# A change to a kernel

A Trainium2 kernel in Tile for eight cores. Each change is traced through the code before it is run; then its result is given, and at the end why.

## The inputs

From the reference program:

~~~python
D_MODEL = 1024
BATCH = 1
SEQ = 1024
DEPTH = 2
N_MIXERS = 2
N_HEADS = 16
HEAD_DIM = D_MODEL // N_HEADS
Q_BLOCK = 128
SSM_GROUP = 16
N_GROUPS = D_MODEL // SSM_GROUP
SSM_STATE = 64
D_FF = 4 * D_MODEL
DT_MIN = 0.001
DT_MAX = 0.1
EPS = 1e-6
N_ATTN_LAYERS = (DEPTH + 1) // 2
N_SSM_LAYERS = DEPTH // 2
kernel_name = "fox_s5_interleaved_hybrid"
_drawn_inputs = setup_float32
def setup_float32(seed: int = 0) -> dict:
    key = jax.random.key(0)
    ks = jax.random.split(key, 20)
    D, H, G, P, C = D_MODEL, N_HEADS, N_GROUPS, SSM_STATE, SSM_GROUP
    nA, nS = N_ATTN_LAYERS, N_SSM_LAYERS
    nrm = jax.random.normal
    x = nrm(ks[0], (BATCH, SEQ, D), jnp.float32)
    norm_mix_g = 1.0 + 0.02 * nrm(ks[1], (DEPTH, D), jnp.float32)
    norm_mlp_g = 1.0 + 0.02 * nrm(ks[2], (DEPTH, D), jnp.float32)
    attn_w_in = nrm(ks[3], (nA, D, 3 * D + H), jnp.float32) * D ** -0.5
    attn_b_f = jax.random.uniform(ks[4], (nA, H), jnp.float32, 1.0, 6.0)
    attn_q_g = 1.0 + 0.02 * nrm(ks[5], (nA, HEAD_DIM), jnp.float32)
    attn_k_g = 1.0 + 0.02 * nrm(ks[6], (nA, HEAD_DIM), jnp.float32)
    attn_w_out = nrm(ks[7], (nA, D, D), jnp.float32) * D ** -0.5
    ssm_w_in = nrm(ks[8], (nS, D, D), jnp.float32) * D ** -0.5
    ssm_a_re = -0.5 * (1.0 + 0.02 * nrm(ks[9], (nS, G, P), jnp.float32))
    ssm_a_im = jnp.broadcast_to(jnp.pi * jnp.arange(P, dtype=jnp.float32), (nS, G, P))
    ssm_b_re = nrm(ks[10], (nS, G, P, C), jnp.float32) * (2.0 * C) ** -0.5
    ssm_b_im = nrm(ks[11], (nS, G, P, C), jnp.float32) * (2.0 * C) ** -0.5
    ssm_c_re = nrm(ks[12], (nS, G, C, P), jnp.float32) * (2.0 * P) ** -0.5
    ssm_c_im = nrm(ks[13], (nS, G, C, P), jnp.float32) * (2.0 * P) ** -0.5
    ssm_log_dt = jax.random.uniform(ks[14], (nS, G), jnp.float32,
                                    math.log(DT_MIN), math.log(DT_MAX))
    ssm_d = nrm(ks[15], (nS, D), jnp.float32)
    ssm_w_glu = nrm(ks[16], (nS, D, 2 * D), jnp.float32) * D ** -0.5
    mlp_w1 = nrm(ks[17], (DEPTH, D, D_FF), jnp.float32) * D ** -0.5
    mlp_w2 = nrm(ks[18], (DEPTH, D_FF, D), jnp.float32) * D_FF ** -0.5
    return {"x": x, "norm_mix_g": norm_mix_g, "norm_mlp_g": norm_mlp_g,
            "attn_w_in": attn_w_in, "attn_b_f": attn_b_f, "attn_q_g": attn_q_g,
            "attn_k_g": attn_k_g, "attn_w_out": attn_w_out,
            "ssm_w_in": ssm_w_in, "ssm_a_re": ssm_a_re, "ssm_a_im": ssm_a_im,
            "ssm_b_re": ssm_b_re, "ssm_b_im": ssm_b_im, "ssm_c_re": ssm_c_re,
            "ssm_c_im": ssm_c_im, "ssm_log_dt": ssm_log_dt, "ssm_d": ssm_d,
            "ssm_w_glu": ssm_w_glu, "mlp_w1": mlp_w1, "mlp_w2": mlp_w2}
def setup_float32(seed=0):
    import zlib
    import numpy as np
    out = dict(_drawn_inputs(seed))
    spreads = {}
    factors = {'norm_mix_g': 4.603,
     'attn_q_g': 8.0,
     'attn_k_g': 8.0,
     'ssm_a_re': 64.0,
     'ssm_a_im': 27.104,
     'ssm_b_re': 35.448,
     'ssm_b_im': 38.448,
     'ssm_c_re': 37.176,
     'ssm_c_im': 39.352,
     'ssm_log_dt': 33.6,
     'norm_mlp_g': 6.731}
    for name, (base, spread) in spreads.items():
        noise = np.random.default_rng([zlib.crc32(name.encode()), seed]).standard_normal(out[name].shape)
        drawn = base * np.exp(spread * noise) if base else spread * noise
        out[name] = __import__('jax').numpy.asarray(drawn.astype(out[name].dtype))
    for name, factor in factors.items():
        out[name] = (out[name] * factor).astype(out[name].dtype)
    return out
def setup_inputs():
    return {k: jnp.asarray(v).astype(jnp.bfloat16) for k, v in setup_float32(0).items()}
~~~

## The kernel

This version passes the check below. Parts that the changes do not touch are left out, as marked.

~~~python
import math
import concourse.bass as bass
from concourse import mybir
from concourse.masks import make_identity
ALL = [list(range(8))]
F32 = mybir.dt.float32
BF = mybir.dt.bfloat16
FP16 = mybir.dt.float16
ACT = mybir.ActivationFunctionType
OP = mybir.AluOpType
AX = mybir.AxisListType
CORES = ("core_a", "core_b", "hbm")
P = 128
D = 1024
S = 1024
KT = 8
HD = 64
L = 16
NCH = S // L
EPS = 1e-6
TWO_PI = 2.0 * math.pi
C1 = 6.28125
C2 = TWO_PI - 6.28125
MAGIC = 12582912.0
PI_CLAMP = 3.1415925
MASK = -1.0e30
def input_shard_spec():
    return {
        "attn_b_f": (None, CORES),
        "ssm_a_re": (None, CORES, None),
        "ssm_a_im": (None, CORES, None),
        "ssm_b_re": (None, CORES, None, None),
        "ssm_b_im": (None, CORES, None, None),
        "ssm_c_re": (None, CORES, None, None),
        "ssm_c_im": (None, CORES, None, None),
        "ssm_log_dt": (None, CORES),
        "ssm_d": (None, CORES),
        "mlp_w1": (None, None, CORES),
    }
def kernel(tc, ins, outs):
    nc = tc.nc
    V, A, T, G = nc.vector, nc.scalar, nc.tensor, nc.gpsimd
    out = outs[0]
    from contextlib import ExitStack
    with ExitStack() as st:
        st.enter_context(tc.manual_schedule())
        cst = st.enter_context(tc.tile_pool(name="cst", bufs=1))
        wp = st.enter_context(tc.tile_pool(name="wp", bufs=1))
        wk = st.enter_context(tc.tile_pool(name="wk", bufs=2))
        big = st.enter_context(tc.tile_pool(name="big", bufs=1))
        at_st = ExitStack()
        at = at_st.enter_context(tc.tile_pool(name="at", bufs=1))
        ps_st = ExitStack()
        psp = ps_st.enter_context(tc.tile_pool(name="psp", bufs=2, space=bass.MemoryType.PSUM))
        def pt2(dt=F32):
            return psp.tile([P, 1024 if dt == F32 else 2048], dt, tag="c", name="psc")
        def pta(dt=F32):
            return psp.tile([P, 512 if dt == F32 else 1024], dt, tag="a", name="psa")
        def ptb(dt=F32):
            return psp.tile([P, 512 if dt == F32 else 1024], dt, tag="b", name="psb")
        wz = cst.tile([P, 512], BF, name="wz")
        G.memset(wz[:], 0.0)
        def warm(n, bank, cols=512):
            t = bank()
            for _ in range(n):
                T.matmul(t[:, 0:cols], lhsT=wz[:, 0:P], rhs=wz[:, 0:cols], start=True, stop=True)
        pid = nc.sync.partition_id()
        xts = [None] * 8
        def load_x(i0, m, tag):
            t = big.tile([P, m, D], BF, name=f"x{i0}", tag=tag)
            nc.sync.dma_start(out=t[:], in_=ins["x"][0, i0 * P:(i0 + m) * P, :].rearrange("(m p) d -> p m d", p=P))
            for j in range(m):
                xts[i0 + j] = t[:, j, :]
        win = ins["attn_w_in"][0].rearrange("(k p) c -> p k c", p=P)
        wq = at.tile([P, KT, 386], BF, name="wq")
        gm = cst.tile([P, 2, KT], BF, name="gm")
        gl = cst.tile([P, 2, KT], BF, name="gl")
        qkg = cst.tile([P, 2], BF, name="qkg")
        bfb = cst.tile([P, 2], BF, name="bfb")
        with nc.allow_non_contiguous_dma(reason="small parameters"):
            load_x(0, 1, "aR0")
            nc.scalar.dma_start(out=gm[:], in_=ins["norm_mix_g"].rearrange("l (k p) -> p l k", p=P))
            load_x(1, 1, "aR1")
            nc.sync.dma_start(out=wq[:, :, 384:386], in_=win[:, :, bass.ds(pid * 2 + 3 * D, 2)])
            load_x(2, 2, "gat0")
            load_x(4, 2, "gat1")
            load_x(6, 2, "gat2")
            for s in range(3):
                nc.sync.dma_start(
                    out=wq[:, :, s * P:(s + 1) * P], in_=win[:, :, bass.ds(pid * P + s * D, P)]
                )
        pa_ = cst.tile([P, 3, 4], BF, name="pa_")
        Bb = cst.tile([P, 2, 4, 16], BF, name="Bb")
        Cn = cst.tile([P, 2, 2, 64], BF, name="Cn")
        dv = cst.tile([P, 1], BF, name="dv")
        with nc.allow_non_contiguous_dma(reason="small parameters"):
            nc.sync.dma_start(out=gl[:], in_=ins["norm_mlp_g"].rearrange("l (k p) -> p l k", p=P))
            for g2 in range(2):
                hs = slice(g2 * 64, g2 * 64 + 64)
                nc.sync.dma_start(out=pa_[hs, 0, :], in_=ins["ssm_a_re"][0].rearrange("(q g) p -> g p q", g=2)[g2])
                nc.sync.dma_start(out=pa_[hs, 1, :], in_=ins["ssm_a_im"][0].rearrange("(q g) p -> g p q", g=2)[g2])
                nc.sync.dma_start(out=pa_[hs, 2, :],
                                    in_=ins["ssm_log_dt"][0].rearrange("(q g) -> g q", g=2)[g2].partition_broadcast(64))
                for ri, nm_ in enumerate(("ssm_b_re", "ssm_b_im")):
                    nc.sync.dma_start(out=Bb[hs, ri], in_=ins[nm_][0].rearrange("(q g) p c -> g p q c", g=2)[g2])
            for ri, nm_ in enumerate(("ssm_c_re", "ssm_c_im")):
                for dup in range(2):
                    nc.sync.dma_start(out=Cn[:, ri, dup, :], in_=ins[nm_][0].rearrange("g c p -> (g c) p"))
            nc.sync.dma_start(out=dv[:], in_=ins["ssm_d"].rearrange("o d -> d o"))
        xo = big.tile([P, D], BF, name="xo", tag="res", bufs=3)
        nc.sync.dma_start(out=xo[:], in_=ins["x"][0, bass.ds(pid * P, P), :])
        def load16(src, name, after=None):
            t = wp.tile([P, 8, D], BF, name=name, tag="w16", bufs=5)
            if after is not None:
                G.tensor_copy(t[0:1, 0, 0:1], after[0:1].rearrange("p a b c -> p (a b c)")[:, 0:1] if len(after.shape) == 4
                              else after[0:1, 0, 0:1])
            nc.sync.dma_start(out=t[:], in_=src)
            return t
        def rows(w):
            return w.rearrange("(k p) c -> p k c", p=P)
        wo = load16(rows(ins["attn_w_out"][0]), "wo")
        def load_w1(l, after=None):
            t = wp.tile([P, KT, 512], BF, name=f"w1_{l}", tag="w1")
            if after is not None:
                G.tensor_copy(t[0:1, 0, 0:1], after[0:1, 0, 0:1])
            nc.sync.dma_start(out=t[:], in_=rows(ins["mlp_w1"][l]))
            return t
        w2v = [ins["mlp_w2"][l].rearrange("(r f p) c -> p f r c", p=P, f=4) for l in range(2)]
        w1 = [load_w1(0), None]
        w2 = [[load16(w2v[0][:, f], f"w2_0_{f}") for f in range(4)], []]
        idf = cst.tile([P, P], F32, name="idf")
        make_identity(nc, idf[:])
        idb = cst.tile([P, P], BF, name="idb")
        V.tensor_copy(idb[:], idf[:])
        idh = cst.tile([P, P], FP16, name="idh")
        V.tensor_copy(idh[:], idf[:])
        mhalf = cst.tile([P, 8], F32, name="mhalf")
        G.memset(mhalf[:], -0.5)
        one1 = cst.tile([P, 1], F32, name="one1")
        G.memset(one1[:], 1.0)
        with nc.allow_non_contiguous_dma(reason="small parameters"):
            G.dma_start(out=bfb[:], in_=ins["attn_b_f"][0].partition_broadcast(P))
            for hh in range(2):
                G.dma_start(out=qkg[hh * 64:hh * 64 + 64, 0:1], in_=ins["attn_q_g"].rearrange("o d -> d o"))
                G.dma_start(out=qkg[hh * 64:hh * 64 + 64, 1:2], in_=ins["attn_k_g"].rearrange("o d -> d o"))
        tri = cst.tile([P, P], F32, name="tri")
        G.memset(tri[:], 1.0)
        G.affine_select(out=tri[:], in_=tri[:], compare_op=OP.is_ge, fill=0.0, base=0,
                        pattern=[[1, P]], channel_multiplier=-1)
        ones = cst.tile([P, P], F32, name="ones")
        G.memset(ones[:], 1.0)
        mkq = cst.tile([P, P], BF, name="mkq")
        G.memset(mkq[:], 0.0)
        G.affine_select(out=mkq[:], in_=mkq[:], compare_op=OP.is_ge, fill=MASK, base=0,
                        pattern=[[-1, P]], channel_multiplier=1)
        qT = [at.tile([66, S], FP16, name="qT0"), at.tile([P, S], FP16, name="qT1")]
        kT = [at.tile([66, S], FP16, name="kT0"), at.tile([P, S], FP16, name="kT1")]
        AR = [slice(64, 66), slice(0, 2)]
        A0 = [slice(64, 65), slice(0, 1)]
        G.memset(qT[1][0:64, :], 0.0)
        G.memset(kT[1][0:64, :], 0.0)
# ... lines 162 to 164 left out
        bm = cst.tile([P, 4, 32], F32, name="bm")
        G.memset(bm[:], 1.0)
        G.affine_select(out=bm[:], in_=bm[:], compare_op=OP.is_ge, fill=0.0, base=0,
                        pattern=[[-32, 4], [0, 32]], channel_multiplier=1)
        G.affine_select(out=bm[:], in_=bm[:], compare_op=OP.is_ge, fill=0.0, base=31,
                        pattern=[[32, 4], [0, 32]], channel_multiplier=-1)
        bmf = bm[:].rearrange("p a b -> p (a b)")
        NA = (L + 1) * 4
        NR = 4 * NCH
        io = cst.tile([P, L + 1], F32, name="io")
        G.iota(io[:], pattern=[[1, L + 1]], base=0, channel_multiplier=0, allow_small_or_imprecise_dtypes=True)
        ion = cst.tile([P, NCH], F32, name="ion")
        G.iota(ion[:], pattern=[[1, NCH]], base=0, channel_multiplier=0, allow_small_or_imprecise_dtypes=True)
        gmf = cst.tile([P, 2, KT], F32, name="gmf")
        glf = cst.tile([P, 2, KT], F32, name="glf")
        scv = cst.tile([P, 2], F32, name="scv")
        vv = at.tile([P, 8, 2, HD + 1], BF, name="vv")
        G.memset(vv[:, :, :, HD:HD + 1], 1.0)
        ka = at.tile([P, 8, 2, 2], FP16, name="ka")
        snd = big.tile([P, 8, P], BF, name="snd", tag="snd")
        hT = [at.tile([P, KT, P], FP16, name=f"hT{i}") for i in range(8)]
        fb = at.tile([P, 8, 2], F32, name="fb")
        ss8 = at.tile([P, 8], F32, name="ss8")
        pf = ptb()
        V.tensor_copy(gmf[:], gm[:])
        def fmm(i):
            for k in range(KT):
                T.matmul(pf[:, 2 * i:2 * i + 2], lhsT=hT[i][:, k, :], rhs=wq[:, k, 384:386], start=k == 0, stop=k == KT - 1)
        for i in range(8):
            tp = pta(BF)
            for k in range(KT):
                T.transpose(tp[:, k * P:(k + 1) * P], xts[i][:, k * P:(k + 1) * P], idb[:])
            V.tensor_tensor(out=hT[i][:], in0=tp[:].rearrange("p (k t) -> p k t", k=KT),
                            in1=gmf[:, 0].unsqueeze(2).to_broadcast([P, KT, P]), op=OP.mult)
            junk = wk.tile([P, D], BF, name="junk", bufs=1)
            A.activation(out=junk[:], in_=xts[i], func=ACT.Square, accum_out=ss8[:, i:i + 1])
            if i >= 1:
                fmm(i - 1)
            if i in (3, 5):
                warm(2, pt2)
            elif i >= 6:
                warm(3, pt2)
        V.tensor_scalar(out=scv[:, 0:1], in0=qkg[:, 0:1], scalar1=0.125, scalar2=None, op0=OP.mult)
        V.tensor_copy(scv[:, 1:2], qkg[:, 1:2])
        ms8 = at.tile([P, 8], F32, name="ms8")
        G.tensor_scalar(out=ms8[:], in0=ss8[:], scalar1=1.0 / D, scalar2=EPS, op0=OP.mult, op1=OP.add)
        ep8 = at.tile([P, 8], F32, name="ep8")
        G.tensor_scalar(out=ep8[:], in0=ms8[:], scalar1=EPS, scalar2=None, op0=OP.mult)
        r8 = at.tile([P, 8], F32, name="r8")
        G.tensor_tensor(out=r8[:], in0=ms8[:], in1=mhalf[:], op=OP.pow)
        def rstd(ss, n, m, name):
            t = wk.tile([P, m], F32, name=name + "a", tag="rs_a%d" % m)
            G.tensor_scalar(out=t[:], in0=ss, scalar1=1.0 / n, scalar2=EPS, op0=OP.mult, op1=OP.add)
            r = wk.tile([P, m], F32, name=name + "b", tag="rs_b%d" % m)
            G.tensor_tensor(out=r[:], in0=t[:], in1=mhalf[:, 0:m], op=OP.pow)
            return r
        sc = {}
        def sm(name, n=4):
            sc[name] = cst.tile([P, n], F32, name="s_" + name)
            return sc[name][:]
        def tt(o, a, b, op):
            V.tensor_tensor(out=o, in0=a, in1=b, op=op)
        def ts(o, a, s1, op0, s2=None, op1=OP.bypass):
            if s2 is None:
                V.tensor_scalar(out=o, in0=a, scalar1=s1, scalar2=None, op0=op0)
            else:
                V.tensor_scalar(out=o, in0=a, scalar1=s1, scalar2=s2, op0=op0, op1=op1)
        def stt(o, a, s, b, op0, op1):
            V.scalar_tensor_tensor(out=o, in0=a, scalar=s, in1=b, op0=op0, op1=op1)
        def gtt(o, a, b, op):
            G.tensor_tensor(out=o, in0=a, in1=b, op=op)
        def gts(o, a, s1, op0, s2=None, op1=OP.bypass):
            if s2 is None:
                G.tensor_scalar(out=o, in0=a, scalar1=s1, scalar2=None, op0=op0)
            else:
                G.tensor_scalar(out=o, in0=a, scalar1=s1, scalar2=s2, op0=op0, op1=op1)
        def reduce_angle(o, a, tmp):
            gts(tmp, a, 1.0 / TWO_PI, OP.mult, MAGIC, OP.add)
            gts(tmp, tmp, -MAGIC, OP.add)
            gts(o, tmp, -C1, OP.mult)
            gtt(o, o, a, OP.add)
            gts(tmp, tmp, -C2, OP.mult)
            gtt(o, o, tmp, OP.add)
            gts(o, o, PI_CLAMP, OP.min, -PI_CLAMP, OP.max)
        ang = cst.tile([P, NA + NR], F32, name="ang")
        angt = cst.tile([P, NA + NR], F32, name="angt")
        angr = cst.tile([P, NA + NR], F32, name="angr")
        mg = cst.tile([P, L + 1, 4], F32, name="mg")
        rx = cst.tile([P, L + 1, 4], F32, name="rx")
        mone = cst.tile([P, 4], F32, name="mone")
# ... lines 255 to 257 left out
        def prep_a():
            G.memset(mone[:], -1.0)
            G.tensor_copy(are, pa_[:, 0, :])
            G.tensor_copy(aim, pa_[:, 1, :])
            A.activation(out=dt, in_=pa_[:, 2, :], func=ACT.Exp)
            gtt(t1, are, are, OP.mult)
            gtt(t2, aim, aim, OP.mult)
            gtt(den, t1, t2, OP.add)
            gtt(rden, den, mone[:], OP.pow)
            gtt(xx, dt, are, OP.mult)
            gtt(th, dt, aim, OP.mult)
            A.activation(out=tnh, in_=xx, func=ACT.Tanh, scale=0.5)
            gtt(rx[:], io[:].unsqueeze(2).to_broadcast([P, L + 1, 4]), xx.unsqueeze(1).to_broadcast([P, L + 1, 4]), OP.mult)
            A.activation(out=mg[:], in_=rx[:], func=ACT.Exp)
            reduce_angle(thr, th, tmp4)
            gts(phi, thr, float(L), OP.mult)
            reduce_angle(phr, phi, tmp4)
            gts(t1, tnh, -1.0, OP.mult, 1.0, OP.add)
            gtt(t2, t1, mone[:], OP.pow)
            gts(em1, tnh, 2.0, OP.mult)
            gtt(em1, em1, t2, OP.mult)
            gts(mag, em1, 1.0, OP.add)
            gtt(ang[:, 0:NA].rearrange("p (r q) -> p r q", q=4), io[:].unsqueeze(2).to_broadcast([P, L + 1, 4]),
                thr.unsqueeze(1).to_broadcast([P, L + 1, 4]), OP.mult)
            gtt(ang[:, NA:].rearrange("p (q n) -> p q n", q=4), phr.unsqueeze(2).to_broadcast([P, 4, NCH]),
                ion[:].unsqueeze(1).to_broadcast([P, 4, NCH]), OP.mult)
            reduce_angle(angr[:], ang[:], angt[:])
        qkvs, r4s, qns = {}, {}, {}
        def proj(i):
            pq = pt2() if i % 2 == 0 else ptb()
            qkvs[i] = pq
            for k in range(KT):
                T.matmul(pq[:, 0:384], lhsT=hT[i][:, k, :], rhs=wq[:, k, 0:384], start=k == 0, stop=k == KT - 1)
            sq = at.tile([P, 4, HD], F32, name="sq", bufs=2)
            A.activation(out=sq[:], in_=pq[:, 0:256].rearrange("p (a d) -> p a d", a=4), func=ACT.Square)
            s4 = wk.tile([P, 4], F32, name="s4")
            V.tensor_reduce(out=s4[:], in_=sq[:], axis=AX.X, op=OP.add)
            t4 = wk.tile([P, 4], F32, name="t4")
            G.tensor_scalar(out=t4[:], in0=s4[:], scalar1=1.0 / HD, scalar2=ep8[:, i:i + 1], op0=OP.mult, op1=OP.add)
            r4 = wk.tile([P, 4], F32, name="r4")
            G.tensor_tensor(out=r4[:], in0=t4[:], in1=mhalf[:, 0:4], op=OP.pow)
            r4s[i] = r4
            A.activation(out=vv[:, i, :, 0:HD], in_=pq[:, 256:384].rearrange("p (a d) -> p a d", a=2), func=ACT.Copy,
                         scale=r8[:, i:i + 1])
        def norm(i):
            qn = at.tile([P, 4, HD], FP16, name="qn", bufs=4)
            qns[i] = qn
            V.tensor_tensor(out=qn[:], in0=qkvs[i][:, 0:256].rearrange("p (a d) -> p a d", a=4),
                            in1=r4s[i][:].unsqueeze(2).to_broadcast([P, 4, HD]), op=OP.mult)
        def qkt(g):
            pk = pta(FP16)
            for a in range(2):
                for j in range(2):
                    T.transpose(pk[:, (2 * a + j) * P:(2 * a + j + 1) * P],
                                qns[2 * g + j][:, 2 * a:2 * a + 2, :].rearrange("p a d -> p (a d)"), idh[:])
            tsl = slice(2 * g * P, (2 * g + 2) * P)
            for a, dst in ((0, qT), (1, kT)):
                for hh in range(2):
                    rw = slice(64 * hh, 64 * hh + 64)
                    src = pk[rw, 256 * a:256 * a + 256]
                    V.tensor_scalar(out=dst[hh][rw, tsl], in0=src, scalar1=scv[rw, a:a + 1], scalar2=None,
                                    op0=OP.mult)
        lf = at.tile([P, 2, 8], F32, name="lf")
        accp = at.tile([P, 2, 9], F32, name="accp")
        gate_na = []
        def gate1():
            V.tensor_tensor(out=fb[:], in0=pf[:, 0:16].rearrange("p (i h) -> p i h", h=2),
                            in1=r8[:].unsqueeze(2).to_broadcast([P, 8, 2]), op=OP.mult)
            V.tensor_tensor(out=fb[:], in0=fb[:], in1=bfb[:].unsqueeze(1).to_broadcast([P, 8, 2]), op=OP.add)
            na = at.tile([P, 8, 2], F32, name="na")
            V.scalar_tensor_tensor(out=na[:], in0=fb[:], scalar=-1.0, in1=fb[:], op0=OP.mult, op1=OP.min)
            A.activation(out=na[:], in_=na[:], func=ACT.Exp)
            gate_na.append(na)
        def gate1b():
            na = gate_na[0]
            A.activation(out=na[:], in_=na[:], func=ACT.Ln, bias=one1[:])
            V.scalar_tensor_tensor(out=lf[:].rearrange("p h i -> p i h"), in0=fb[:], scalar=0.0, in1=na[:], op0=OP.min,
                                   op1=OP.subtract)
            V.memset(accp[:, :, 0:1], 0.0)
            for hh in range(2):
                V.tensor_tensor_scan(out=accp[:, hh, 1:9], data0=ones[:, 0:8], data1=lf[:, hh, :], initial=0.0,
                                     op0=OP.mult, op1=OP.add)
        def gate2():
            pc = pta()
            pcv = pc[:, 0:16].rearrange("p (h i) -> p h i", h=2)
            T.matmul(pcv, lhsT=tri[:], rhs=lf[:], start=True, stop=False)
            T.matmul(pcv, lhsT=ones[:], rhs=accp[:, :, 0:8], start=False, stop=True)
            pci = pc[:, 0:16].rearrange("p (h i) -> p i h", h=2)
            V.tensor_scalar(out=ka[:, :, :, 0], in0=pci, scalar1=-1.0 / 64, scalar2=None, op0=OP.mult)
            V.scalar_tensor_tensor(out=ka[:, :, :, 1], in0=ka[:, :, :, 0], scalar=-64.0, in1=pci, op0=OP.mult,
                                   op1=OP.subtract)
        def gate3(hh):
                pk = pta(FP16)
                for i in range(8):
                    T.transpose(pk[AR[hh], i * P:(i + 1) * P], ka[:, i, hh, :], idh[:])
                A.copy(kT[hh][AR[hh], :], pk[AR[hh], :])
        s1s, Ps, sums, pos = {}, {}, {}, {}
        ORDER = (0, 1, 2, 3, 7, 6, 5, 4)
        def scores(u):
# ... lines 357 to 366 left out
            nm = wk.tile([P, 1], F32, name="nm", bufs=4)
            V.tensor_reduce(out=nm[:], in_=s1[:, 0:n], axis=AX.X, op=OP.max, negate=True)
            s1s[u] = (s1, nm, n)
        def expo(u):
            s1, nm, n = s1s.pop(u)
            Pm = at.tile([P, S], BF, name="Pm", bufs=3)
            A.activation(out=Pm[:, 0:n], in_=s1[:, 0:n], func=ACT.Exp, bias=nm[:])
            Ps[u] = Pm
        def ptrans(u):
            i, hh = ORDER[u // 2], u % 2
            tp = pta(BF)
            for j in range(i + 1):
                T.transpose(tp[:, j * P:(j + 1) * P], Ps[u][:, j * P:(j + 1) * P], idb[:])
            PT = at.tile([P, S], BF, name="PT", bufs=3)
            (V.tensor_copy if hh == 0 or u == 15 else A.copy)(PT[:, 0:(i + 1) * P], tp[:, 0:(i + 1) * P])
            Ps[u] = PT
        def pv(u):
            i, hh = ORDER[u // 2], u % 2
            if hh == 0:
                pos[i] = ptb()
            po = pos[i]
            for j in range(i + 1):
                T.matmul(po[:, hh * 65:(hh + 1) * 65], lhsT=Ps[u][:, j * P:(j + 1) * P], rhs=vv[:, j, hh, :],
                         start=j == 0, stop=j == i)
            if hh == 1:
                pov = po[:, 0:130].rearrange("p (h d) -> p h d", h=2)
                rec = wk.tile([P, 2, 1], F32, name="rec")
                V.reciprocal(out=rec[:], in_=pov[:, :, HD:HD + 1])
                on = wk.tile([P, 2, HD], BF, name="on")
                V.tensor_tensor(out=on[:], in0=pov[:, :, 0:HD], in1=rec[:].to_broadcast([P, 2, HD]), op=OP.mult)
                sums[i] = on
        def otr(t):
            i = ORDER[t]
            pot = ptb(BF)
            T.transpose(pot[:, 0:P], sums[i][:].rearrange("p h d -> p (h d)"), idb[:])
            A.copy(snd[:, i, :], pot[:, 0:P])
        def step(s):
            if s < 16:
                scores(s)
            if 0 <= s - 2 < 16:
                ptrans(s - 2)
            if s < 16:
                expo(s)
            if 0 <= s - 3 < 16:
                pv(s - 3)
            if s >= 5 and s % 2 == 1 and (s - 5) // 2 < 8:
                otr((s - 5) // 2)
        proj(0)
        fmm(7)
        gate1()
        proj(1)
        norm(0)
        proj(2)
        gate1b()
        norm(1)
        proj(3)
        gate2()
        qkt(0)
        norm(2)
        proj(4)
        gate3(0)
        norm(3)
        proj(5)
        gate3(1)
        qkt(1)
        norm(4)
        proj(6)
        norm(5)
        step(0)
        proj(7)
        step(1)
        qkt(2)
        norm(6)
        step(2)
        norm(7)
        step(3)
        qkt(3)
        for s in range(4, 7):
            step(s)
        prep_a()
        for s in range(7, 20):
            step(s)
        def alltoall(dst, src):
            with tc.collective(replica_groups=ALL, shared_outs=[dst], sems=1) as cc:
                (recv,) = cc.sems
                inc = cc.remote_dma_broadcast_einops(dst, src, remote_sem=recv, rearrange="R p S t -> S p R t")
                cc.wait_inc(recv, inc, acquire=[dst])
        oT = big.tile([P, 8, P], BF, name="oT", tag="za")
        alltoall(oT[:], snd[:])
        V.tensor_copy(glf[:], gl[:])
        warm(4, pt2)
        ps_st.close()
        ps8 = st.enter_context(tc.tile_pool(name="ps8", bufs=8, space=bass.MemoryType.PSUM))
        def pb(dt=F32):
            return ps8.tile([P, 512 if dt == F32 else 1024], dt, tag="p", name="psb")
        at_st.close()
        sp = st.enter_context(tc.tile_pool(name="sp", bufs=1, reuse_waits="tile"))
        sn = sp.tile([P, NA + NR], F32, name="sn")
        cs = sp.tile([P, NA + NR], F32, name="cs")
        c1m = sp.tile([P, NA + NR], F32, name="c1m")
        A.activation(out=cs[:], in_=angr[:], func=ACT.Sin, scale=0.5)
        A.activation(out=sn[:], in_=angr[:], func=ACT.Sin)
        def tquarter(src, g, q, name):
            dst = big.tile([P, 2, P], BF, name=name, tag=f"xT{q}")
            tp = pb(BF)
            for k in range(2):
                c0 = (2 * q + k) * P
                T.transpose(tp[:, k * P:(k + 1) * P], src[:, c0:c0 + P], idb[:])
            V.tensor_tensor(out=dst[:], in0=tp[:, 0:2 * P].rearrange("p (k t) -> p k t", k=2),
                            in1=g[:, 2 * q:2 * q + 2].unsqueeze(2).to_broadcast([P, 2, P]), op=OP.mult)
            return dst
        def mlp_in(l, quarter, xin):
# ... lines 479 to 484 left out
            gat = [big.tile([P, 8, 2, P], BF, name=f"gat{l}_{q}", tag=f"gat{q}") for q in range(4)]
            with tc.collective(replica_groups=ALL, shared_outs=[g[:] for g in gat], sems=4) as cc:
                for q in range(4):
                    inc = cc.remote_dma_broadcast_einops(gat[q][:], xT[q][:], remote_sem=cc.sems[q],
                                                         repeat="R p k t -> S p R k t")
                    cc.wait_inc(cc.sems[q], inc, acquire=[gat[q][:]])
            junk = wk.tile([P, D], BF, name="junk", bufs=1)
            ss = wk.tile([P, 1], F32, name="ssm")
            A.activation(out=junk[:], in_=xin[:], func=ACT.Square, accum_out=ss[:])
            ms = wk.tile([P, 1], F32, name="msm")
            V.tensor_scalar(out=ms[:], in0=ss[:], scalar1=1.0 / D, scalar2=EPS, op0=OP.mult, op1=OP.add)
            r2 = wk.tile([P, 1], F32, name="r2m")
            V.reciprocal(out=r2[:], in_=ms[:])
            return gat, r2
        def mlp1(l, gat, between=None):
# ... lines 500 to 503 left out
            def mm(f, c, k):
                T.matmul(accs[f][c], lhsT=w1[l][:, k, f * P:(f + 1) * P],
                         rhs=gat[k // 2][:, 4 * c:4 * c + 4, k % 2, :], start=k == 0, stop=k == KT - 1)
# ... lines 507 to 510 left out
            aT = big.tile([P, 4, S], BF, name=f"aT{l}", tag="aT")
            aR = [big.tile([P, 8, P], BF, name=f"aR{l}_{f}", tag=f"aR{f}") for f in range(4)]
            for f in range(4):
                for c in range(2):
                    for k in range(4, 8):
                        mm(f, c, k)
                    rl = wk.tile([P, 512], BF, name="rl", bufs=4)
# ... lines 518 to 521 left out
            with tc.collective(replica_groups=ALL, shared_outs=[a[:] for a in aR], sems=4) as cc:
                for f in range(4):
                    inc = cc.remote_dma_broadcast_einops(
                        aR[f][:], aT[:, f, :].rearrange("p (s t) -> p s t", s=8), remote_sem=cc.sems[f],
                        rearrange="R p S t -> S p R t")
                    cc.wait_inc(cc.sems[f], inc, acquire=[aR[f][:]])
            return aR
        def mlp2(l, aR, ps, c0, c1, f):
            for rr in range(8):
                T.matmul(ps, lhsT=aR[f][:, rr, :], rhs=w2[l][f][:, rr, c0:c1],
                         start=f == 0 and rr == 0, stop=f == 3 and rr == 7)
        x2 = big.tile([P, D], BF, name="x2", tag="res", bufs=3)
        x3 = big.tile([P, D], BF, name="x3", tag="res", bufs=3)
        def quarter0(q):
            cw = slice(256 * q, 256 * q + 256)
            pq = pb()[:, 0:256]
            for k in range(KT):
                T.matmul(pq, lhsT=oT[:, k, :], rhs=wo[:, k, cw], start=k == 0, stop=k == KT - 1)
            V.tensor_tensor(out=x2[:, cw], in0=pq, in1=xo[:, cw], op=OP.add)
        gat0, r20 = mlp_in(0, quarter0, x2)
# ... lines 542 to 545 left out
        PW = sp.tile([P, 2, L + 1, 4], F32, name="PW")
# ... lines 547 to 559 left out
        sB = sp.tile([P, 2, 4, 16], F32, name="sB")
        u1 = sp.tile([P, 4, 16], F32, name="u1")
        u2 = sp.tile([P, 4, 16], F32, name="u2")
# ... lines 563 to 569 left out
        Zz = [sp.tile([P, L, 4, 32], BF, name=f"Zz{ri}") for ri in range(2)]
        Cw = [sp.tile([P, L, 4, 32], BF, name=f"Cw{ri}") for ri in range(2)]
        for t in Zz + Cw:
            G.memset(t[:], 0.0)
        q1 = sp.tile([P, L, 4, 16], F32, name="q1", tag="q1")
        q2 = sp.tile([P, L, 4, 16], F32, name="q2", tag="q2")
        def cplx(dst, pw0, src, conj_sign):
            pw = lambda ri: PW[:, ri, pw0:pw0 + L, :].unsqueeze(3).to_broadcast([P, L, 4, 16])
            sb = lambda ri: src[:, ri].unsqueeze(1).to_broadcast([P, L, 4, 16])
# ... lines 579 to 594 left out
        aR0 = mlp1(0, gat0)
# ... lines 596 to 598 left out
        Cp = sp.tile([P, 2, 4, 16], F32, name="Cp")
        Cz = sp.tile([P, 2, 4, 32], BF, name="Cz")
# ... lines 601 to 610 left out
        RC = cs[:, NA:]
        RS = sn[:, NA:]
        dec = sp.tile([P, 2, 4, NCH], F32, name="dec")
# ... lines 614 to 616 left out
        ZT = sp.tile([P, 2, L, P], BF, name="ZT")
        def ztr(ri):
            for b in range(2):
                tp = pb(BF)
                for j in range(8):
                    T.transpose(tp[:, j * P:(j + 1) * P], Zz[ri][:, b * 8 + j].rearrange("p q c -> p (q c)"), idb[:])
                A.copy(ZT[:, ri, b * 8:(b + 1) * 8, :],
                       tp[:].rearrange("p (j m) -> p j m", j=8))
# ... lines 625 to 629 left out
        def x3_quarter(q):
            cw = slice(q * 256, q * 256 + 256)
            V.scalar_tensor_tensor(out=x3[:, cw], in0=pm[q // 2][:, (q % 2) * 256:(q % 2) * 256 + 256],
                                   scalar=r20[:], in1=x2[:, cw], op0=OP.mult, op1=OP.add)
# ... lines 634 to 644 left out
        junk = wk.tile([P, D], BF, name="junk", bufs=1)
        ss3 = wk.tile([P, 1], F32, name="ss3")
        A.activation(out=junk[:], in_=x3[:], func=ACT.Square, accum_out=ss3[:])
        r3 = rstd(ss3[:], D, 1, "r3")
        dg = sp.tile([P, P], F32, name="dg")
        G.tensor_scalar(out=dg[:], in0=idf[:], scalar1=r3[:], scalar2=None, op0=OP.mult)
        pu = [pb(), pb()]
        def umm(s_):
            for k in range(KT):
                T.matmul(pu[s_ // 4][:, (s_ % 4) * P:(s_ % 4 + 1) * P], lhsT=wi[:, k, s_ * P:(s_ + 1) * P],
                         rhs=x3T[k // 2][:, k % 2, :], start=k == 0, stop=k == KT - 1)
# ... lines 656 to 659 left out
        rb = sp.tile([P, P], F32, name="rb")
# ... lines 661 to 663 left out
        us = big.tile([P, 8, P], BF, name="us", tag="snd")
# ... lines 665 to 667 left out
        ua = big.tile([P, 8, P], BF, name="ua", tag="rcv")
        alltoall(ua[:], us[:])
        ztr(1)
        KTp = sp.tile([P, L, P], BF, name="KTp")
# ... lines 672 to 679 left out
        dvf = sp.tile([P, 1], F32, name="dvf")
# ... lines 681 to 687 left out
        Vs = sp.tile([P, 2, 4, NCH], F32, name="Vs", tag="q2")
        T1 = sp.tile([P, 2, 4 * NCH], F32, name="T1")
        T2 = sp.tile([P, 2, 4 * NCH], F32, name="T2")
        T3 = sp.tile([P, 2, 2, 2 * NCH], F32, name="T3")
        X = sp.tile([P, 2, 4, NCH + 1], BF, name="X")
        G.memset(X[:, :, :, 0:1], 0.0)
        py = [pb(), pb()]
        pyv = [t[:].rearrange("p (l n) -> p l n", l=L // 2) for t in py]
        def vmm(q):
            pv_ = pb()
            rows = slice(32 * q, 32 * q + 32)
            for ri in range(2):
                for r in range(L):
                    T.matmul(pv_[:, ri * NCH:(ri + 1) * NCH], lhsT=ZT[rows, ri, L - 1 - r, :], rhs=uv[rows, r, :],
                             start=r == 0, stop=r == L - 1, tile_position=(32 * q, 0))
            A.copy(Vs[:, :, q, :], pv_[:, 0:2 * NCH].rearrange("p (a n) -> p a n", a=2))
        def conv(t):
            for bk in range(2):
                lo, hi = max(t, 8 * bk), 8 * bk + 8
                if lo >= hi:
                    continue
                T.matmul(pyv[bk][:, lo - 8 * bk:hi - 8 * bk, :], lhsT=KTp[:, t, :], rhs=uv[:, lo - t:hi - t, :], start=t == 0, stop=False,
                         skip_group_check=True)
# ... lines 711 to 728 left out
        def carry(h):
            for r in range(L):
                for ri in range(2):
                    for q in (2 * h, 2 * h + 1):
                        T.matmul(pyv[r // 8][32 * q:32 * q + 32, r % 8, :], lhsT=Cw[ri][:, r, q, :], rhs=X[:, ri, q, 0:NCH], start=False,
                                 stop=h == 1 and q == 3 and r % 8 == 7 and ri == 1, skip_group_check=True,
                                 tile_position=(0, 32 * q))
# ... lines 736 to 745 left out
        zs = big.tile([P, 8, P], BF, name="zs", tag="snd")
# ... lines 747 to 749 left out
        za = big.tile([P, 8, P], BF, name="za", tag="za")
# ... lines 751 to 753 left out
        x4 = big.tile([P, D], BF, name="x4", tag="res", bufs=3)
        sg = sp.tile([P, D], F32, name="sg", tag="q1")
        gv = sp.tile([P, D], BF, name="gv", tag="T1")
        def quarter1(q):
            cw = slice(256 * q, 256 * q + 256)
            pgv = [pb(), pb()]
            for w_, o in ((wga, 0), (wgb, 1)):
                for k in range(KT):
                    T.matmul(pgv[o][:, 0:256], lhsT=za[:, k, :], rhs=w_[:, k, cw], start=k == 0, stop=k == KT - 1)
            A.activation(out=sg[:, cw], in_=pgv[0][:, 0:256], func=ACT.Sigmoid)
            tt(gv[:, cw], pgv[1][:, 0:256], sg[:, cw], OP.mult)
            tt(x4[:, cw], gv[:, cw], x3[:, cw], OP.add)
        PIECES = ((0, 256), (256, 256), (512, 256), (768, 128), (896, 128))
        def finish1(aR, r2):
            x5 = big.tile([P, D], BF, name="x5", tag="res", bufs=3)
            fin = [big.tile([P, 8, w_], BF, name=f"fin{c}", tag=f"gat{c}" if c < 4 else "aT")
# ... lines 770 to 779 left out
            with tc.collective(replica_groups=ALL, shared_outs=[f_[:] for f_ in fin], sems=len(PIECES)) as cc:
                for c, (c0, w_) in enumerate(PIECES):
                    inc = cc.remote_dma_broadcast_einops(fin[c][:], x5[:, c0:c0 + w_], remote_sem=cc.sems[c],
                                                         repeat="R p f -> S p R f")
                    cc.wait_inc(cc.sems[c], inc, acquire=[fin[c][:]])
            for c, (c0, w_) in enumerate(PIECES):
                nc.sync.dma_start(out=out[0].rearrange("(r p) c -> p r c", p=P)[:, :, c0:c0 + w_], in_=fin[c][:])
        gat1, r21 = mlp_in(1, quarter1, x4)
        w2[1].append(load16(w2v[1][:, 2], "w2_1_2", after=gat1[3]))
        w23 = wp.tile([P, 8, D], BF, name="w2_1_3", tag="w16", bufs=5)
        def w23_part(c, eng, after):
            eng.tensor_copy(w23[0:1, 2 * c, 0:1], after)
            nc.sync.dma_start(out=w23[:, 2 * c:2 * c + 2, :], in_=w2v[1][:, 3, 2 * c:2 * c + 2, :])
        def between(f, c, aT):
            if c == 0 and f in (1, 2):
                w23_part(f - 1, V, aT[0:1, f, 0:1])
        aR1 = mlp1(1, gat1, between)
# ... lines 797 to 801 left out
~~~

## The check

Each version is built for the chip and then run in the instruction-level simulator with its race detector on. The run must end, and the outputs must be finite and agree with the reference within bounds. A version can fail by a data race, a semaphore race, a deadlock, NaN or inf, wrong values, a read of memory that it has not written, or a refusal by the build. The simulator fills memory that was never written with NaN and refuses most reads of bytes that still belong to an earlier tile. Tile gives a tile its slot at its first write; tiles of one tag take their slots in the order in which the code first writes them, while other ready work may be reordered; a deadlock over slots is found when the kernel is built.

## Change 1, to the kernel above

~~~diff
--- before.py
+++ after.py
@@ -26,6 +26,7 @@
 MASK = -1.0e30
 def input_shard_spec():
     return {
+        "x": (None, CORES, None),
         "attn_b_f": (None, CORES),
         "ssm_a_re": (None, CORES, None),
         "ssm_a_im": (None, CORES, None),
@@ -52,43 +53,45 @@
         at = at_st.enter_context(tc.tile_pool(name="at", bufs=1))
         ps_st = ExitStack()
         psp = ps_st.enter_context(tc.tile_pool(name="psp", bufs=2, space=bass.MemoryType.PSUM))
+        def pr(dt=F32):
+            return psp.tile([P, 512 if dt == F32 else 1024], dt, tag="p", name="psr", bufs=8, offset=0)
         def pt2(dt=F32):
-            return psp.tile([P, 1024 if dt == F32 else 2048], dt, tag="c", name="psc")
+            return psp.tile([P, 1024 if dt == F32 else 2048], dt, tag="c", name="psc", offset=4096)
         def pta(dt=F32):
-            return psp.tile([P, 512 if dt == F32 else 1024], dt, tag="a", name="psa")
+            return psp.tile([P, 512 if dt == F32 else 1024], dt, tag="a", name="psa", offset=0)
         def ptb(dt=F32):
-            return psp.tile([P, 512 if dt == F32 else 1024], dt, tag="b", name="psb")
+            return psp.tile([P, 512 if dt == F32 else 1024], dt, tag="b", name="psb", offset=12288)
+        idf = cst.tile([P, P], F32, name="idf")
+        make_identity(nc, idf[:])
+        idh = cst.tile([P, P], FP16, name="idh")
+        V.tensor_copy(idh[:], idf[:])
+        idb = cst.tile([P, P], BF, name="idb")
+        V.tensor_copy(idb[:], idf[:])
+        mhalf = cst.tile([P, 8], F32, name="mhalf")
+        G.memset(mhalf[:], -0.5)
         wz = cst.tile([P, 512], BF, name="wz")
         G.memset(wz[:], 0.0)
         def warm(n, bank, cols=512):
             t = bank()
             for _ in range(n):
                 T.matmul(t[:, 0:cols], lhsT=wz[:, 0:P], rhs=wz[:, 0:cols], start=True, stop=True)
+        xo = big.tile([P, D], BF, name="xo", tag="res", bufs=3)
+        nc.sync.dma_start(out=xo[:], in_=ins["x"][0])
+        gm = cst.tile([P, 2, KT], BF, name="gm")
+        with nc.allow_non_contiguous_dma(reason="small parameters"):
+            nc.scalar.dma_start(out=gm[:], in_=ins["norm_mix_g"].rearrange("l (k p) -> p l k", p=P))
         pid = nc.sync.partition_id()
-        xts = [None] * 8
-        def load_x(i0, m, tag):
-            t = big.tile([P, m, D], BF, name=f"x{i0}", tag=tag)
-            nc.sync.dma_start(out=t[:], in_=ins["x"][0, i0 * P:(i0 + m) * P, :].rearrange("(m p) d -> p m d", p=P))
-            for j in range(m):
-                xts[i0 + j] = t[:, j, :]
         win = ins["attn_w_in"][0].rearrange("(k p) c -> p k c", p=P)
         wq = at.tile([P, KT, 386], BF, name="wq")
-        gm = cst.tile([P, 2, KT], BF, name="gm")
         gl = cst.tile([P, 2, KT], BF, name="gl")
         qkg = cst.tile([P, 2], BF, name="qkg")
         bfb = cst.tile([P, 2], BF, name="bfb")
         with nc.allow_non_contiguous_dma(reason="small parameters"):
-            load_x(0, 1, "aR0")
-            nc.scalar.dma_start(out=gm[:], in_=ins["norm_mix_g"].rearrange("l (k p) -> p l k", p=P))
-            load_x(1, 1, "aR1")
-            nc.sync.dma_start(out=wq[:, :, 384:386], in_=win[:, :, bass.ds(pid * 2 + 3 * D, 2)])
-            load_x(2, 2, "gat0")
-            load_x(4, 2, "gat1")
-            load_x(6, 2, "gat2")
             for s in range(3):
                 nc.sync.dma_start(
                     out=wq[:, :, s * P:(s + 1) * P], in_=win[:, :, bass.ds(pid * P + s * D, P)]
                 )
+            nc.sync.dma_start(out=wq[:, :, 384:386], in_=win[:, :, bass.ds(pid * 2 + 3 * D, 2)])
         pa_ = cst.tile([P, 3, 4], BF, name="pa_")
         Bb = cst.tile([P, 2, 4, 16], BF, name="Bb")
         Cn = cst.tile([P, 2, 2, 64], BF, name="Cn")
@@ -107,8 +110,6 @@
                 for dup in range(2):
                     nc.sync.dma_start(out=Cn[:, ri, dup, :], in_=ins[nm_][0].rearrange("g c p -> (g c) p"))
             nc.sync.dma_start(out=dv[:], in_=ins["ssm_d"].rearrange("o d -> d o"))
-        xo = big.tile([P, D], BF, name="xo", tag="res", bufs=3)
-        nc.sync.dma_start(out=xo[:], in_=ins["x"][0, bass.ds(pid * P, P), :])
         def load16(src, name, after=None):
             t = wp.tile([P, 8, D], BF, name=name, tag="w16", bufs=5)
             if after is not None:
@@ -128,14 +129,40 @@
         w2v = [ins["mlp_w2"][l].rearrange("(r f p) c -> p f r c", p=P, f=4) for l in range(2)]
         w1 = [load_w1(0), None]
         w2 = [[load16(w2v[0][:, f], f"w2_0_{f}") for f in range(4)], []]
-        idf = cst.tile([P, P], F32, name="idf")
-        make_identity(nc, idf[:])
-        idb = cst.tile([P, P], BF, name="idb")
-        V.tensor_copy(idb[:], idf[:])
-        idh = cst.tile([P, P], FP16, name="idh")
-        V.tensor_copy(idh[:], idf[:])
-        mhalf = cst.tile([P, 8], F32, name="mhalf")
-        G.memset(mhalf[:], -0.5)
+        gmf = cst.tile([P, 2, KT], F32, name="gmf")
+        glf = cst.tile([P, 2, KT], F32, name="glf")
+        scv = cst.tile([P, 2], F32, name="scv")
+        V.tensor_copy(gmf[:], gm[:])
+        def rstd(ss, n, m, name):
+            t = wk.tile([P, m], F32, name=name + "a", tag="rs_a%d" % m)
+            G.tensor_scalar(out=t[:], in0=ss, scalar1=1.0 / n, scalar2=EPS, op0=OP.mult, op1=OP.add)
+            r = wk.tile([P, m], F32, name=name + "b", tag="rs_b%d" % m)
+            G.tensor_tensor(out=r[:], in0=t[:], in1=mhalf[:, 0:m], op=OP.pow)
+            return r
+        warm(6, pr)
+        junk = wk.tile([P, D], BF, name="junk", bufs=1)
+        ss0 = wk.tile([P, 1], F32, name="ss0")
+        A.activation(out=junk[:], in_=xo[:], func=ACT.Square, accum_out=ss0[:])
+        r0 = rstd(ss0[:], D, 1, "r0")
+        xn = at.tile([P, D], FP16, name="xn")
+        hq = []
+        for q in range(4):
+            cw = slice(256 * q, 256 * q + 256)
+            V.tensor_scalar(out=xn[:, cw], in0=xo[:, cw], scalar1=r0[:], scalar2=None, op0=OP.mult)
+            tp = pr(FP16)
+            for k in range(2):
+                c0 = (2 * q + k) * P
+                T.transpose(tp[:, k * P:(k + 1) * P], xn[:, c0:c0 + P], idh[:])
+            dst = at.tile([P, 2, P], FP16, name=f"hq{q}")
+            V.tensor_tensor(out=dst[:], in0=tp[:, 0:2 * P].rearrange("p (k t) -> p k t", k=2),
+                            in1=gmf[:, 0, 2 * q:2 * q + 2].unsqueeze(2).to_broadcast([P, 2, P]), op=OP.mult)
+            hq.append(dst)
+        hT = [at.tile([P, 8, 2, P], FP16, name=f"hT{q}") for q in range(4)]
+        with tc.collective(replica_groups=ALL, shared_outs=[h[:] for h in hT], sems=4) as cc:
+            for q in range(4):
+                inc = cc.remote_dma_broadcast_einops(hT[q][:], hq[q][:], remote_sem=cc.sems[q],
+                                                     repeat="R p k t -> S p R k t")
+                cc.wait_inc(cc.sems[q], inc, acquire=[hT[q][:]])
         one1 = cst.tile([P, 1], F32, name="one1")
         G.memset(one1[:], 1.0)
         with nc.allow_non_contiguous_dma(reason="small parameters"):
@@ -175,49 +202,13 @@
         G.iota(io[:], pattern=[[1, L + 1]], base=0, channel_multiplier=0, allow_small_or_imprecise_dtypes=True)
         ion = cst.tile([P, NCH], F32, name="ion")
         G.iota(ion[:], pattern=[[1, NCH]], base=0, channel_multiplier=0, allow_small_or_imprecise_dtypes=True)
-        gmf = cst.tile([P, 2, KT], F32, name="gmf")
-        glf = cst.tile([P, 2, KT], F32, name="glf")
-        scv = cst.tile([P, 2], F32, name="scv")
         vv = at.tile([P, 8, 2, HD + 1], BF, name="vv")
         G.memset(vv[:, :, :, HD:HD + 1], 1.0)
         ka = at.tile([P, 8, 2, 2], FP16, name="ka")
         snd = big.tile([P, 8, P], BF, name="snd", tag="snd")
-        hT = [at.tile([P, KT, P], FP16, name=f"hT{i}") for i in range(8)]
         fb = at.tile([P, 8, 2], F32, name="fb")
-        ss8 = at.tile([P, 8], F32, name="ss8")
-        pf = ptb()
-        V.tensor_copy(gmf[:], gm[:])
-        def fmm(i):
-            for k in range(KT):
-                T.matmul(pf[:, 2 * i:2 * i + 2], lhsT=hT[i][:, k, :], rhs=wq[:, k, 384:386], start=k == 0, stop=k == KT - 1)
-        for i in range(8):
-            tp = pta(BF)
-            for k in range(KT):
-                T.transpose(tp[:, k * P:(k + 1) * P], xts[i][:, k * P:(k + 1) * P], idb[:])
-            V.tensor_tensor(out=hT[i][:], in0=tp[:].rearrange("p (k t) -> p k t", k=KT),
-                            in1=gmf[:, 0].unsqueeze(2).to_broadcast([P, KT, P]), op=OP.mult)
-            junk = wk.tile([P, D], BF, name="junk", bufs=1)
-            A.activation(out=junk[:], in_=xts[i], func=ACT.Square, accum_out=ss8[:, i:i + 1])
-            if i >= 1:
-                fmm(i - 1)
-            if i in (3, 5):
-                warm(2, pt2)
-            elif i >= 6:
-                warm(3, pt2)
         V.tensor_scalar(out=scv[:, 0:1], in0=qkg[:, 0:1], scalar1=0.125, scalar2=None, op0=OP.mult)
         V.tensor_copy(scv[:, 1:2], qkg[:, 1:2])
-        ms8 = at.tile([P, 8], F32, name="ms8")
-        G.tensor_scalar(out=ms8[:], in0=ss8[:], scalar1=1.0 / D, scalar2=EPS, op0=OP.mult, op1=OP.add)
-        ep8 = at.tile([P, 8], F32, name="ep8")
-        G.tensor_scalar(out=ep8[:], in0=ms8[:], scalar1=EPS, scalar2=None, op0=OP.mult)
-        r8 = at.tile([P, 8], F32, name="r8")
-        G.tensor_tensor(out=r8[:], in0=ms8[:], in1=mhalf[:], op=OP.pow)
-        def rstd(ss, n, m, name):
-            t = wk.tile([P, m], F32, name=name + "a", tag="rs_a%d" % m)
-            G.tensor_scalar(out=t[:], in0=ss, scalar1=1.0 / n, scalar2=EPS, op0=OP.mult, op1=OP.add)
-            r = wk.tile([P, m], F32, name=name + "b", tag="rs_b%d" % m)
-            G.tensor_tensor(out=r[:], in0=t[:], in1=mhalf[:, 0:m], op=OP.pow)
-            return r
         sc = {}
         def sm(name, n=4):
             sc[name] = cst.tile([P, n], F32, name="s_" + name)
@@ -282,28 +273,27 @@
             gtt(ang[:, NA:].rearrange("p (q n) -> p q n", q=4), phr.unsqueeze(2).to_broadcast([P, 4, NCH]),
                 ion[:].unsqueeze(1).to_broadcast([P, 4, NCH]), OP.mult)
             reduce_angle(angr[:], ang[:], angt[:])
-        qkvs, r4s, qns = {}, {}, {}
-        def proj(i):
-            pq = pt2() if i % 2 == 0 else ptb()
-            qkvs[i] = pq
-            for k in range(KT):
-                T.matmul(pq[:, 0:384], lhsT=hT[i][:, k, :], rhs=wq[:, k, 0:384], start=k == 0, stop=k == KT - 1)
+        qns = {}
+        pqs = [None] * 8
+        s4s, r4s = {}, {}
+        def proj(i, k, n=386):
+            T.matmul(pqs[i][:, 0:n], lhsT=hT[k // 2][:, i, k % 2, :], rhs=wq[:, k, 0:n], start=k == 0, stop=k == KT - 1)
+        def gates_in(i):
+            V.tensor_tensor(out=fb[:, i, :], in0=pqs[i][:, 384:386], in1=bfb[:], op=OP.add)
+        def stats(i):
             sq = at.tile([P, 4, HD], F32, name="sq", bufs=2)
-            A.activation(out=sq[:], in_=pq[:, 0:256].rearrange("p (a d) -> p a d", a=4), func=ACT.Square)
-            s4 = wk.tile([P, 4], F32, name="s4")
-            V.tensor_reduce(out=s4[:], in_=sq[:], axis=AX.X, op=OP.add)
-            t4 = wk.tile([P, 4], F32, name="t4")
-            G.tensor_scalar(out=t4[:], in0=s4[:], scalar1=1.0 / HD, scalar2=ep8[:, i:i + 1], op0=OP.mult, op1=OP.add)
-            r4 = wk.tile([P, 4], F32, name="r4")
-            G.tensor_tensor(out=r4[:], in0=t4[:], in1=mhalf[:, 0:4], op=OP.pow)
-            r4s[i] = r4
-            A.activation(out=vv[:, i, :, 0:HD], in_=pq[:, 256:384].rearrange("p (a d) -> p a d", a=2), func=ACT.Copy,
-                         scale=r8[:, i:i + 1])
+            A.activation(out=sq[:], in_=pqs[i][:, 0:256].rearrange("p (a d) -> p a d", a=4), func=ACT.Square)
+            if i % 2 == 0:
+                s4s[i // 2] = wk.tile([P, 2, 4], F32, name="s4")
+            V.tensor_reduce(out=s4s[i // 2][:, i % 2], in_=sq[:], axis=AX.X, op=OP.add)
+            A.copy(vv[:, i, :, 0:HD], pqs[i][:, 256:384].rearrange("p (a d) -> p a d", a=2))
+            if i % 2 == 1:
+                r4s[i // 2] = rstd(s4s[i // 2][:].rearrange("p a b -> p (a b)"), HD, 8, "rqk")
         def norm(i):
             qn = at.tile([P, 4, HD], FP16, name="qn", bufs=4)
             qns[i] = qn
-            V.tensor_tensor(out=qn[:], in0=qkvs[i][:, 0:256].rearrange("p (a d) -> p a d", a=4),
-                            in1=r4s[i][:].unsqueeze(2).to_broadcast([P, 4, HD]), op=OP.mult)
+            V.tensor_tensor(out=qn[:], in0=pqs[i][:, 0:256].rearrange("p (a d) -> p a d", a=4),
+                            in1=r4s[i // 2][:, 4 * (i % 2):4 * (i % 2) + 4].unsqueeze(2).to_broadcast([P, 4, HD]), op=OP.mult)
         def qkt(g):
             pk = pta(FP16)
             for a in range(2):
@@ -321,9 +311,6 @@
         accp = at.tile([P, 2, 9], F32, name="accp")
         gate_na = []
         def gate1():
-            V.tensor_tensor(out=fb[:], in0=pf[:, 0:16].rearrange("p (i h) -> p i h", h=2),
-                            in1=r8[:].unsqueeze(2).to_broadcast([P, 8, 2]), op=OP.mult)
-            V.tensor_tensor(out=fb[:], in0=fb[:], in1=bfb[:].unsqueeze(1).to_broadcast([P, 8, 2]), op=OP.add)
             na = at.tile([P, 8, 2], F32, name="na")
             V.scalar_tensor_tensor(out=na[:], in0=fb[:], scalar=-1.0, in1=fb[:], op0=OP.mult, op1=OP.min)
             A.activation(out=na[:], in_=na[:], func=ACT.Exp)
@@ -411,33 +398,47 @@
                 pv(s - 3)
             if s >= 5 and s % 2 == 1 and (s - 5) // 2 < 8:
                 otr((s - 5) // 2)
-        proj(0)
-        fmm(7)
+        for _ in range(3):
+            warm(4, pr)
+        for i in range(8):
+            pqs[i] = pr()
+        for q in range(3):
+            for i in range(6):
+                proj(i, 2 * q)
+                proj(i, 2 * q + 1)
+        for i in range(6):
+            proj(i, 6)
+            proj(i, 7)
+            stats(i)
+        for i in (6, 7):
+            for k in range(KT):
+                T.matmul(pqs[i][:, 384:386], lhsT=hT[k // 2][:, i, k % 2, :], rhs=wq[:, k, 384:386], start=k == 0, stop=k == KT - 1)
+        for i in range(8):
+            gates_in(i)
         gate1()
-        proj(1)
+        gate1b()
         norm(0)
-        proj(2)
-        gate1b()
         norm(1)
-        proj(3)
+        for k in range(KT):
+            proj(6, k, 384)
         gate2()
         qkt(0)
         norm(2)
-        proj(4)
+        norm(3)
+        for k in range(KT):
+            proj(7, k, 384)
         gate3(0)
-        norm(3)
-        proj(5)
         gate3(1)
         qkt(1)
+        stats(6)
+        stats(7)
+        step(0)
         norm(4)
-        proj(6)
         norm(5)
-        step(0)
-        proj(7)
+        qkt(2)
         step(1)
-        qkt(2)
+        step(2)
         norm(6)
-        step(2)
         norm(7)
         step(3)
         qkt(3)
~~~

### Trace

1. Hunks in order.
 - Spec: `x` is sharded on axis 1, so `ins["x"]` is [1,128,1024] per core.
 - PSUM helpers: tag "p" gets 8 bufs at offset 0. "a" is at 0, "c" at 4096, "b" at 12288. Identities and `mhalf` move up.
 - Loads: `xo` comes from `ins["x"][0]`; the `load_x` tiles on aR0, aR1 and gat0-2 go.
 - New block: local rstd, scaled `xn`, four transposes into `hq[q]`, a four-semaphore all-gather into `hT[q]` [P,8,2,P].
 - Removed: local transposes, `fmm`, `pf`, `ss8`, `ms8`, `ep8`, `r8`.
 - `proj` becomes per (i,k) with 386 columns; `gates_in` and `stats` are new; `norm` reads `r4s[i//2]`.
 - The main sequence is reordered.

2. Shard order. The old `xo` took rows `pid*P`; the new one takes the CORES shard. Does shard number equal `pid`? Head weights are picked by `pid * 2 + 3 * D`, while `attn_b_f` comes by the CORES shard, and the two must name the same heads. The order therefore agrees, and `xo` still pairs with block S of `alltoall`.

3. Arithmetic. Old: q used raw x, and `ep8 = EPS*ms` compensated; v and gates were scaled by `r8`. New: `xn = xo*r0`, then `gmf`, so q, k, v and gates arrive normalised. `rstd(..., HD, 8, "rqk")` uses plain EPS, which is equivalent. `A.copy` into `vv` needs no scale, and `gates_in` adds `bfb` directly. The ones column of `vv` remains. Values in `xn` and `hT` stay tens at most, far inside fp16, and fp16 against bf16 `wq` was already the operand pair.

4. Gather indices. `hq[q][:, k, :]` holds feature block 2q+k. `repeat="R p k t -> S p R k t"` puts sender R at `hT[q][:, R, k, :]`. `proj(i, k)` reads `hT[k // 2][:, i, k % 2, :]`: for k=0, q=0 half 0; for k=5, q=2 half 1; for k=7, q=3 half 1. All match `wq[:, k]`. Each part has its own `cc.sems[q]` and a `wait_inc(..., acquire=[hT[q][:]])` before the readers, and `hT` names its destinations in `shared_outs`. The same shapes serve `gat`. No increment is shared between waits.

5. New early operands. `mhalf`, `idf`, `idh` and `gm` are written before `rstd`, the transposes and `gmf`. Transposes are fp16 in, fp16 out, identity fp16: two 128-column runs, unit step. The Trainium skill's PSUM page says such pairs land at their own addresses on aligned even runs, which these are. GpSimd touches only SBUF here; each Vector instruction has at most one PSUM input.

6. Bank map. Tag "p" is 8 x 2048, banks 0-7. `warm(6, pr)` is slot 0, the four `tp` are slots 1-4, three more warms are 5-7. That is eight, so in rotation `pqs[i]` sits in bank i. "a" covers banks 0-1, "c" 2-3 and 4-5, "b" 6 and 7. Does an aliased tile start while its `pqs` is live?
 - `gate2` takes `pta` in bank 0: `norm(0)`, the last read of `pqs[0]`, precedes it. `qkt(0)` takes bank 1, after `norm(1)`.
 - `step(0)` scores hold up to 4096 bytes: if from `pt2` (those lines are left out), banks 2-3, after `norm(2)` and `norm(3)`.
 - `step(1)`: banks 4-5, after `norm(4)` and `norm(5)`.
 - `step(3)` calls `pv(0)`, `ptb` in bank 6, after `norm(6)`; the next, bank 7, is after `norm(7)`.
 Every release precedes its reuse in program order, provided the pool orders tiles by address across tags, which `offset=` calls for; the printed lines do not show it.

7. Banks 6 and 7 host two groups each. First 384:386 is accumulated over eight k and closed, then `gates_in` reads it, then `proj(6, k, 384)` starts on 0:384. Its `start` clears the bits of the whole bank, not the data. Nothing adds to 384:386 again, and the gate read is already queued earlier with a same-tensor bank dependency. For i<6 each bank has one 386-column group; interleaving over i crosses banks only. The final trip k=7 has `stop`, before `stats(i)`.

8. Ring of `rs_b8`, `wk` bufs 2. `stats(1)`, `stats(3)` and `stats(5)` write r4s[0], [1] and [2] before `norm(0)` is traced. Is there a cycle? The third `pow` on GpSimd must wait for r4s[0], released by `norm(1)` on Vector. Vector before `norm(1)` runs the reduces for 0-5, `gates_in`, `gate1`, `gate1b` and `norm(0)`. These need TensorE groups, ScalarE Exp and Ln, `bfb`, and r4s[0], none of which comes after that `pow` on GpSimd. TensorE reaches gates 6 and 7 without it as well. So Vector advances, frees the slot, and GpSimd resumes.
 The fourth, in `stats(7)`, waits on `norm(2)` and `norm(3)`, which are earlier. `norm(4)` needs r4s[2], already granted.

9. Other rings. `s4` third write (`stats(4)`) waits for the first GpSimd scaling, which is earlier. `rs_a8` is freed by its own `pow`. `sq` bufs 2 is freed by its reduce. `qn` bufs 4: norm 0-3 fill it, `qkt(0)` and `qkt(1)` free it before `norm(4)` and later. `res` still opens with `xo`.

10. Moved readers. `vv[:, 7]` is written in `stats(7)` before `step(0)`. `fb` is complete for eight i before `gate1`. `step(4)` (i=2) has `qkt(1)`; i=7 first occurs at s=8, after `qkt(3)`. `gate3` fills both augmentation rows before `step(0)`. No printed line still names `xts`, `ep8`, `r8`, `pf` or `qkvs`.

11. Space, bytes per partition. wp 81920+8192=90112. big: 6144+16384+8192+8192+2048+6144=47104. cst about 9800; wk about 7000. at: wq 6176, qT and kT 8192, hT 16384, vv 2080, sq 2048, qn 2048, Pm and PT 12288, new xn and hq 4096, small about 330, giving 53642. The sum is about 207700 against about 212,800. Hidden lines keep this approximate; old `hT` was also 16384, so growth is about 4 KiB. `sp` takes the `at` area only after `at_st.close()` and did not change.

12. Weighing. No certain fault appears. The riskiest accesses are the `pta`, `pt2` and `ptb` tiles laid over `pqs`; they are closed by each `norm(i)` standing before the first write of the alias, with the eight earlier `pr` tiles fixing bank i. Next is the third `rs_b8` tile, closed by the absence of any Vector dependency on that `pow` up to `norm(1)`. Residual risk is a slot deadlock at build, then space. The forecast is a pass.

Verdict before the run: it passes the check (chance of passing: 77 in 100).

### Result

The version deadlocked.

~~~text
concourse.bass_interp.DeadlockException: Deadlock detected!
Tile psc_520 (needed by I-521, InstMatmult from kernel.py::351) is waiting for a slot of tag 'c' of pool 'psp' (bufs=2); live tiles on the bytes of that tag's free slots: psr_317, psr_318, psr_319, psr_320.
If tiles on the same bytes must be live at the same time, give one of them other bytes, for example with offset= or a larger ring window.
Core 0, ins I-522, InstMatmult from kernel.py::353 deadlocked waiting for instruction I-521, InstMatmult from kernel.py::351 to start in instruction I-522
Core 0, ins I-524, InstTensorReduce from kernel.py::355 deadlocked waiting for instruction I-522, InstMatmult from kernel.py::353 to complete in instruction I-524
Core 0, ins I-526, InstActivation from kernel.py::360 deadlocked waiting for instruction I-524, InstTensorReduce from kernel.py::355 to complete in instruction I-526
Core 0, ins I-528, InstTensorTensor from kernel.py::295 deadlocked waiting for instruction I-524, InstTensorReduce from kernel.py::355 to start in instruction I-528
Core 0, ins I-530, InstTensorTensor from kernel.py::295 deadlocked waiting for instruction I-528, InstTensorTensor from kernel.py::295 to start in instruction I-530
Core 0, ins I-532, InstMatmult from kernel.py::301 deadlocked waiting for instruction I-528, InstTensorTensor from kernel.py::295 to complete in instruction I-532
Core 0, ins I-532, InstMatmult from kernel.py::301 deadlocked waiting for instruction I-522, InstMatmult from kernel.py::353 to start in instruction I-532
Core 0, ins I-533, InstMatmult from kernel.py::301 deadlocked waiting for instruction I-530, InstTensorTensor from kernel.py::295 to complete in instruction I-533
Core 0, ins I-533, InstMatmult from kernel.py::301 deadlocked waiting for instruction I-532, InstMatmult from kernel.py::301 to start in instruction I-533
Core 0, ins I-534, InstMatmult from kernel.py::301 deadlocked waiting for instruction I-528, InstTen
~~~

## Trying a fix

`psc_520`, the first scores tile of `step(0)`, finds both 'c' slots, banks 2-5, under `psr_317` to `psr_320`. Tiles and instructions share one count: 199 numbers lie between the `pqs` loop and 520, so `pqs[i]` is `psr_(313+i)`, and the four are `pqs[4]` to `pqs[7]`. Trace step 6 put `pqs[i]` in bank i, which these names refute. Their last readers are `norm(4)` to `norm(7)`. I-528 and I-530, `norm(4)` and `norm(5)`, stand on Vector behind reduce I-524, which needs I-522, queued behind I-521. Change 1 set this off by placing `step(0)` before those norms over shared bytes. A repair must issue all four norms before `step(0)`; that holds for any bank order and needs no slot prediction. The message is cut at its end.

~~~diff
--- before.py
+++ after.py
@@ -433,12 +433,12 @@
         stats(6)
         stats(7)
-        step(0)
         norm(4)
         norm(5)
+        norm(6)
+        norm(7)
+        step(0)
         qkt(2)
         step(1)
         step(2)
-        norm(6)
-        norm(7)
         step(3)
         qkt(3)
~~~

After `norm(7)` no `pqs` tile has a reader left, so the 'c' and 'b' slots can be granted whatever their banks. The four norms need four `qn` slots; `qkt(0)` and `qkt(1)` free exactly four earlier. `r4s[2]` and `r4s[3]` come from `stats(5)` and `stats(7)`, also earlier. Space is unchanged. What remains is a fault that the deadlock hid, such as a race or values in the new gather; a pass is likely. Chance of passing: 85 in 100.

The patched version passed the check.

The pass confirms that the slot cycle is gone, and the patch cures it; the patched version was not run on a chip. The message places `pqs[4]` to `pqs[7]` over banks 2-5, but not which tile has which bank. "Needs no slot prediction" holds only for the 'c' and 'b' slots: `gate2` and `qkt(0)` still take 'a' tiles before `norm(2)`, and `gate3` and `qkt(1)` before `norm(4)`, so the patched order still rests on `pqs[2]` to `pqs[7]`, and then on `pqs[4]` to `pqs[7]`, leaving an 'a' slot free. "A repair must issue all four norms before `step(0)`" is too strong: pinning each `pqs` tile's bank in `pr` is another place to mend. Given up is the interleaving of `norm(4)` to `norm(7)` with steps 0 to 2; the gather stays.

## Why change 1 failed

The deciding rule is Tile's: a slot of a tag comes from the free pool at the tile's first write, and bytes shared through `offset=` count across tags, as the message shows. `bufs=8, offset=0` fixes the 16 KiB of tag "p", not the bank of each tile.

Before the change `proj` took its tiles from `pt2` and `ptb`, and no offset laid one tag's bytes over another's. The score tile of `step(0)` then needed one of the two "c" slots, and the tile of `proj(4)`, last read by `norm(4)` before it, gave one up; the tile of `proj(6)` could keep the other.

On a chip. The build stops while the instructions are being ordered, so no program exists and nothing reaches a chip.

The trace in hindsight. Step 6 went wrong: "That is eight, so in rotation `pqs[i]` sits in bank i." The count of eight is right, but rotation was assumed. Under it only `pqs[4]` and `pqs[5]` could lie in banks 2-5 at `step(0)`, not four live tiles. The `warm` and `tp` tiles end early, so their slots return to the free pool, and nothing printed binds call number to bank.

The printed order showed the exposure: four `pqs` tiles were still to be read when `step(0)` asked for a slot, and no line in `pr` kept them off either "c" slot. Step 6 hedged about address overlap across tags, which the message shows is tracked, and not about which slot each tile receives.

Step 12 repeated the error by saying the earlier tiles were "fixing bank i"; it did name the right overlays, and a slot deadlock as the residual risk. Step 6's "Every release precedes its reuse in program order" falls with the rotation. Step 1's "four transposes" are eight, two in each of four `tp` tiles; nothing turns on that. The `rs_b8` ring of step 8 keeps its size and its order of use in the patched version, which passes.

To carry over. When tiles of one many-slot tag share PSUM bytes with other tags, do not derive a tile's bank from the call count: look for a tag or `offset=` that pins it. Otherwise test whether the tiles still awaiting a later read on an in-order engine could cover every slot the next tile may take.
